# A change to a kernel

A Trainium2 kernel in Tile. Each change is traced through the code before it is run; then its result is given, and at the end why.

## The reference

~~~python
import math
import jax, jax.numpy as jnp
from jax import lax
import numpy as np
D_MODEL = 1024
BATCH = 1
SEQ = 512
DEPTH = 2
N_A = DEPTH // 2
N_B = DEPTH - N_A
POOL_WINDOWS = (2, 4, 8, 16)
N_POOL_GROUPS = len(POOL_WINDOWS)
GROUP_CH = D_MODEL // N_POOL_GROUPS
HEAD_DIM = 64
N_Q_HEADS = D_MODEL // HEAD_DIM
N_KV_HEADS = 4
Q_PER_KV = N_Q_HEADS // N_KV_HEADS
WINDOW = 128
BLOCK = 128
ROPE_THETA = 10000.0
ATTN_SCALE = 1.0 / math.sqrt(HEAD_DIM)
NEG_INF = -1e30
D_FF = 2816
CONV_WIDTH = 3
RMS_EPS = 1e-6
kernel_name = "yoco_pool_swa_sink_hybrid"
def rms_norm(x, g):
    xf = x.astype(jnp.float32)
    y = xf * lax.rsqrt(jnp.mean(xf * xf, axis=-1, keepdims=True) + RMS_EPS)
    return (y * g.astype(jnp.float32)).astype(x.dtype)
def pool_mixer(h, w_pool, scale):
    B, S, D = h.shape
    hf = h.astype(jnp.float32)
    csum = jnp.concatenate([jnp.zeros((B, 1, D), jnp.float32), jnp.cumsum(hf, axis=1)], axis=1)
    t = jnp.arange(1, S + 1)
    diffs = []
    for gi, w in enumerate(POOL_WINDOWS):
        sl = slice(gi * GROUP_CH, (gi + 1) * GROUP_CH)
        lo = jnp.maximum(t - w, 0)
        cnt = jnp.minimum(t, w).astype(jnp.float32)
        mean = (csum[:, 1:, sl] - csum[:, lo, sl]) / cnt[None, :, None]
        diffs.append(mean - hf[..., sl])
    d = jnp.stack(diffs, axis=2).astype(h.dtype)
    y = jnp.einsum('bsgc,gcd->bsgd', d, w_pool).reshape(B, S, D)
    return y * scale
def conv_glu_ffn(h, w_in, conv_w, conv_b, w_out):
    S = h.shape[1]
    u = h @ w_in
    up = jnp.pad(u, ((0, 0), (CONV_WIDTH - 1, 0), (0, 0)))
    u = sum(conv_w[k] * up[:, k:k + S] for k in range(CONV_WIDTH)) + conv_b
    gate, val = jnp.split(u, 2, axis=-1)
    return (jax.nn.gelu(gate, approximate=True) * val) @ w_out
def rope(x, cos, sin):
    xf = x.astype(jnp.float32)
    x1, x2 = jnp.split(xf, 2, axis=-1)
    return jnp.concatenate([x1 * cos - x2 * sin, x2 * cos + x1 * sin], axis=-1).astype(x.dtype)
def rope_tables(positions):
    inv_freq = 1.0 / (ROPE_THETA ** (jnp.arange(0, HEAD_DIM, 2, dtype=jnp.float32) / HEAD_DIM))
    ang = positions.astype(jnp.float32)[..., None] * inv_freq
    return jnp.cos(ang)[:, :, None, :], jnp.sin(ang)[:, :, None, :]
def band_blocks(t):
    B, S = t.shape[:2]
    nb = S // BLOCK
    tb = t.reshape(B, nb, BLOCK, N_KV_HEADS, HEAD_DIM)
    prev = jnp.pad(tb, ((0, 0), (1, 0), (0, 0), (0, 0), (0, 0)))[:, :-1]
    return jnp.concatenate([prev, tb], axis=2).astype(jnp.float32)
def swa_sink_attention(q, kk, vv, sinks):
    B, S = q.shape[:2]
    nb = S // BLOCK
    qb = q.reshape(B, nb, BLOCK, N_KV_HEADS, Q_PER_KV, HEAD_DIM).astype(jnp.float32) * ATTN_SCALE
    s = jnp.einsum('bnqhgd,bnkhd->bnhgqk', qb, kk)
    qi = jnp.arange(BLOCK)[:, None]
    kj = jnp.arange(2 * BLOCK)[None, :]
    rel = BLOCK + qi - kj
    blk = jnp.arange(nb)[:, None, None]
    valid = (rel >= 0) & (rel < WINDOW) & (blk * BLOCK + kj - BLOCK >= 0)
    s = jnp.where(valid[None, :, None, None], s, NEG_INF)
    sink = sinks.astype(jnp.float32).reshape(N_KV_HEADS, Q_PER_KV)[None, None, :, :, None, None]
    m = jnp.maximum(jnp.max(s, axis=-1, keepdims=True), sink)
    p = jnp.exp(s - m)
    denom = jnp.sum(p, axis=-1) + jnp.exp(sink - m)[..., 0]
    o = jnp.einsum('bnhgqk,bnkhd->bnhgqd', p, vv) / denom[..., None]
    o = o.transpose(0, 1, 4, 2, 3, 5).reshape(B, S, N_Q_HEADS * HEAD_DIM)
    return o.astype(q.dtype)
def setup_inputs(seed: int = 0) -> dict:
    key = jax.random.key(seed)
    ks = jax.random.split(key, 20)
    f32 = jnp.float32
    D, F = D_MODEL, D_FF
    HQD, HKVD = N_Q_HEADS * HEAD_DIM, N_KV_HEADS * HEAD_DIM
    def gain(k, shape):
        return 1.0 + 0.05 * jax.random.normal(k, shape, f32)
    x = jax.random.normal(ks[0], (BATCH, SEQ, D), f32)
    positions = jnp.broadcast_to(jnp.arange(SEQ, dtype=jnp.int32)[None, :], (BATCH, SEQ))
    return {
        "x": x,
        "positions": positions,
        "mix_pre_g": gain(ks[1], (DEPTH, D)),
        "mix_post_g": gain(ks[2], (DEPTH, D)),
        "pool_w": jax.random.normal(ks[3], (N_A, N_POOL_GROUPS, GROUP_CH, GROUP_CH), f32) * GROUP_CH ** -0.5,
        "pool_scale": 1.0 + 0.1 * jax.random.normal(ks[4], (N_A, D), f32),
        "kv_norm_g": gain(ks[5], (D,)),
        "w_kv": jax.random.normal(ks[6], (D, 2 * HKVD), f32) * D ** -0.5,
        "w_q": jax.random.normal(ks[7], (N_B, D, HQD), f32) * D ** -0.5,
        "w_o": jax.random.normal(ks[8], (N_B, HQD, D), f32) * HQD ** -0.5,
        "sinks": jax.random.normal(ks[9], (N_B, N_Q_HEADS), f32),
        "ffn_pre_g": gain(ks[10], (DEPTH, D)),
        "ffn_post_g": gain(ks[11], (DEPTH, D)),
        "ffn_w_in": jax.random.normal(ks[12], (DEPTH, D, 2 * F), f32) * D ** -0.5,
        "ffn_conv_w": jax.random.normal(ks[13], (DEPTH, CONV_WIDTH, 2 * F), f32) * CONV_WIDTH ** -0.5,
        "ffn_conv_b": 0.01 * jax.random.normal(ks[14], (DEPTH, 2 * F), f32),
        "ffn_w_out": jax.random.normal(ks[15], (DEPTH, F, D), f32) * F ** -0.5,
    }
def reference(x, positions, mix_pre_g, mix_post_g, pool_w, pool_scale, kv_norm_g, w_kv,
              w_q, w_o, sinks, ffn_pre_g, ffn_post_g, ffn_w_in, ffn_conv_w, ffn_conv_b, ffn_w_out):
    B, S, D = x.shape
    cos, sin = rope_tables(positions)
    kk = vv = None
    for layer in range(DEPTH):
        h = rms_norm(x, mix_pre_g[layer])
        if layer < N_A:
            m = pool_mixer(h, pool_w[layer], pool_scale[layer])
        else:
            if layer == N_A:
                hkv = rms_norm(x, kv_norm_g)
                kv = (hkv @ w_kv).reshape(B, S, 2, N_KV_HEADS, HEAD_DIM)
                k_shared = rope(kv[:, :, 0], cos, sin)
                kk, vv = band_blocks(k_shared), band_blocks(kv[:, :, 1])
            j = layer - N_A
            q = rope((h @ w_q[j]).reshape(B, S, N_Q_HEADS, HEAD_DIM), cos, sin)
            m = swa_sink_attention(q, kk, vv, sinks[j]) @ w_o[j]
        x = x + rms_norm(m, mix_post_g[layer])
        f = conv_glu_ffn(rms_norm(x, ffn_pre_g[layer]), ffn_w_in[layer], ffn_conv_w[layer],
                         ffn_conv_b[layer], ffn_w_out[layer])
        x = x + rms_norm(f, ffn_post_g[layer])
    return x
_drawn_inputs = setup_inputs
def setup_inputs(seed=0):
    import zlib
    import numpy as np
    out = dict(_drawn_inputs(seed))
    spreads = {}
    factors = {'sinks': 2.681, 'ffn_conv_b': 3.54}
    for name, (base, spread) in spreads.items():
        noise = np.random.default_rng([zlib.crc32(name.encode()), seed]).standard_normal(out[name].shape)
        drawn = base * np.exp(spread * noise) if base else spread * noise
        out[name] = __import__('jax').numpy.asarray(drawn.astype(out[name].dtype))
    for name, factor in factors.items():
        out[name] = (out[name] * factor).astype(out[name].dtype)
    return out
~~~

## The kernel

This version passes the check below.

~~~python
import math
from contextlib import ExitStack
import numpy as np
import concourse.bass as bass
import concourse.tile as tile
from concourse import mybir
F32 = mybir.dt.float32
F32R = mybir.dt.float32r
I32 = mybir.dt.int32
AF = mybir.ActivationFunctionType
ALU = mybir.AluOpType
PSUM = bass.MemoryType.PSUM
P = 128
S = 512
D = 1024
NB = S // P
KC = D // P
FF = 2816
NF = FF // P
NH = 16
NKV = 4
HD = 64
WINDOWS = (2, 4, 8, 16)
EPS = 1e-6
SCALE = 1.0 / math.sqrt(HD)
NEG = -1e30
THETA = 10000.0
U_POOL = 0
U_IN = (1, 44)
U_OUT = (23, 66)
U_K, U_V, U_Q, U_O = 34, 35, 36, 40
N_UNITS = 77
N_SLOTS = 4
C_ID = 0
C_GAIN = 128
C_LATE = C_GAIN + 24
C_MASK = C_LATE
C_FREQ = C_MASK + 256
C_CONV = C_FREQ + 32
C_END = C_CONV + 2 * 44 * 4
EDGE = max(WINDOWS)
TWO_PI = 2.0 * math.pi
MAGIC = 12582912.0
def _pieces(v, bits, n):
    out = []
    for _ in range(n - 1):
        q = 2.0 ** (math.floor(math.log2(v)) + 1 - bits)
        c = math.floor(v / q) * q
        out.append(c)
        v -= c
    out.append(float(np.float32(v)))
    return out
def build(nc, tc, ctx, a, out):
    ctx_mix = ExitStack()
    pw = ctx.enter_context(tc.tile_pool(name="pw", bufs=N_SLOTS))
    pc = ctx.enter_context(tc.tile_pool(name="pc", bufs=1))
    ps = ctx.enter_context(tc.tile_pool(name="ps", bufs=8, space=PSUM))
    def bank(name):
        return ps.tile([P, 512], F32, tag="ps", name=name)
    warm = pc.tile([P, P], F32, tag="t4", name="warm", bufs=3)
    nc.vector.memset(warm, 1.0)
    row = pc.tile([P, D], F32, tag="bc", name="row", bufs=2)
    nc.vector.memset(row, 0.0)
    nc.sync.dma_start(row[0:1], a["pool_scale"])
    x = [pc.tile([P, D], F32, tag="x", name=f"x{b}", bufs=4) for b in range(NB)]
    for h in range(2):
        nc.sync.dma_start(x[0][:, h * 512 : (h + 1) * 512], a["x"][0][:, h * 512 : (h + 1) * 512])
    cst = pc.tile([P, C_END], F32, tag="cst", name="cst")
    nc.sync.dma_start(cst[:, :C_LATE], a["cst"][:, :C_LATE])
    ident = cst[:, C_ID : C_ID + P]
    mask = cst[:, C_MASK : C_MASK + 256]
    freq = cst[:, C_FREQ : C_FREQ + 32]
    def gain_col(which, kc):
        o = C_GAIN + which * KC + kc
        return cst[:, o : o + 1]
    def conv_col(l, ch, k):
        o = C_CONV + (l * 44 + ch) * 4 + k
        return cst[:, o : o + 1]
    mhalf = pc.tile([P, 1], F32, tag="mhalf", name="mhalf")
    nc.gpsimd.memset(mhalf, -0.5)
    raws, slots = {}, {}
    def load(i):
        if i in raws or i >= N_UNITS:
            return
        r = pw.tile([P, 2048], F32, tag="raw", name=f"raw{i}", bufs=2)
        nc.sync.dma_start(r, a["ws"][i])
        raws[i] = r
    def scale(i, q):
        load(i)
        o = C_GAIN + (1 if i >= U_Q else 2) * KC + 2 * q
        r3 = raws[i][:, q * 512 : (q + 1) * 512].rearrange("p (k c) -> p k c", k=2)
        nc.gpsimd.tensor_tensor(r3, r3, cst[:, o : o + 2].unsqueeze(2).to_broadcast([P, 2, 256]), ALU.mult)
    deferred = []
    def piece(i, q, low=None, defer=False):
        if q == 0:
            load(i)
            slots[i] = (pw.tile([P, 2048], F32R, tag="wh", name=f"wh{i}"), pw.tile([P, 2048], F32R, tag="wl", name=f"wl{i}"))
        s = slice(q * 512, (q + 1) * 512)
        r, hi, lo = raws[i][:, s], slots[i][0][:, s], slots[i][1][:, s]
        nc.scalar.copy(hi, r)
        def rest():
            (low or nc.vector).tensor_tensor(lo, r, hi.bitcast(F32), ALU.subtract)
            if q == 3:
                for k in (1, 2):
                    load(i + k)
        if defer:
            deferred.append(rest)
        else:
            rest()
    def split(i):
        if i in slots or i >= N_UNITS:
            return
        load(i)
        r = raws[i]
        if U_K <= i < U_O:
            for q in range(4):
                scale(i, q)
            for q in range(4):
                piece(i, q)
            return
        hi = pw.tile([P, 2048], F32R, tag="wh", name=f"wh{i}")
        lo = pw.tile([P, 2048], F32R, tag="wl", name=f"wl{i}")
        for h in range(2):
            s = slice(h * 1024, (h + 1) * 1024)
            nc.scalar.copy(hi[:, s], r[:, s])
            nc.vector.tensor_tensor(lo[:, s], r[:, s], hi[:, s].bitcast(F32), ALU.subtract)
        slots[i] = (hi, lo)
        for k in (1, 2):
            load(i + k)
    def ahead(i):
        for k in range(i, i + N_SLOTS):
            split(k)
    def bcast_row(ap, name):
        t = pc.tile([P, D], F32, tag="bc", name=name, bufs=2)
        nc.sync.dma_start(t, ap.partition_broadcast(P))
        return t
    def rstd_of(src, junk, name):
        ss = pc.tile([P, 4], F32, tag="ss", name=f"ss_{name}", bufs=6)
        for h in range(2):
            nc.scalar.activation(junk[:, h * 512 : (h + 1) * 512], src[h], AF.Square, scale=1.0 / math.sqrt(D),
                                 accum_out=ss[:, h : h + 1])
        nc.gpsimd.tensor_scalar(ss[:, 0:1], ss[:, 0:1], EPS, None, ALU.add)
        nc.gpsimd.tensor_tensor(ss[:, 2:3], ss[:, 0:1], ss[:, 1:2], ALU.add)
        nc.gpsimd.tensor_tensor(ss[:, 3:4], ss[:, 2:3], mhalf, ALU.pow)
        return ss[:, 3:4]
    def halves(t):
        return [t[:, h * 512 : (h + 1) * 512] for h in range(2)]
    def post_norm(b, acc, grow, name, store=None):
        t = pc.tile([P, D], F32, tag="t4", name=f"pt_{name}{b}", bufs=3)
        r = rstd_of(acc, t, f"p_{name}{b}")
        gs, ts_, xs = halves(grow), halves(t), halves(x[b])
        for h in range(2):
            nc.vector.tensor_tensor(ts_[h], acc[h], gs[h], ALU.mult)
        for h in range(2):
            nc.vector.scalar_tensor_tensor(xs[h], ts_[h], r, xs[h], ALU.mult, ALU.add)
            if store is not None:
                nc.sync.dma_start(store[b][:, h * 512 : (h + 1) * 512], xs[h])
    def pre_norm(b, grow, name):
        xn = pc.tile([P, D], F32, tag="t4", name=f"xn_{name}{b}", bufs=3)
        r = rstd_of(halves(x[b]), xn, f"n_{name}{b}")
        for h in range(2):
            o, i = halves(xn)[h], halves(x[b])[h]
            if grow is None:
                nc.vector.tensor_scalar(o, i, r, None, ALU.mult)
            else:
                nc.vector.scalar_tensor_tensor(o, i, r, halves(grow)[h], ALU.mult, ALU.mult)
        return xn
    def new_xT(name):
        h = pc.tile([P, NB, KC, P], F32R, tag="xTh", name=f"xTh_{name}")
        l = pc.tile([P, NB, KC, P], F32R, tag="xTl", name=f"xTl_{name}")
        return h, l
    def transpose_in(b, xn, xT, name):
        for h in range(2):
            pt = bank(f"tr_{name}{b}{h}")
            for k in range(4):
                kc = h * 4 + k
                nc.tensor.transpose(pt[:, k * P : (k + 1) * P], xn[:, kc * P : (kc + 1) * P], ident)
            hi = xT[0][:, b, h * 4 : (h + 1) * 4, :].rearrange("p k t -> p (k t)")
            lo = xT[1][:, b, h * 4 : (h + 1) * 4, :].rearrange("p k t -> p (k t)")
            nc.scalar.copy(hi, pt)
            nc.vector.tensor_tensor(lo, pt, hi.bitcast(F32), ALU.subtract)
    def mm3(acc, ah, al, bh, bl, first, last):
        nc.tensor.matmul(acc, ah, bh, start=first, stop=False)
        nc.tensor.matmul(acc, ah, bl, start=False, stop=False)
        nc.tensor.matmul(acc, al, bh, start=False, stop=last)
    xT = new_xT("f0")
    pm = ctx_mix.enter_context(tc.tile_pool(name="mix", bufs=1, reuse_waits="tile"))
    band = pm.tile([P, 4, 2 * P + EDGE], F32, tag="band", name="band")
    nc.sync.dma_start(band, a["band"])
    nc.sync.dma_start(x[1], a["x"][1])
    load(U_POOL)
    nc.sync.dma_start(x[2], a["x"][2])
    nc.sync.dma_start(x[3], a["x"][3])
    post_row = bcast_row(a["mix_post_g"][0], "mpost0")
    load(U_IN[0])
    pre_row = bcast_row(a["ffn_pre_g"][0], "fpre0")
    load(U_IN[0] + 1)
    nc.sync.dma_start(cst[:, C_LATE:], a["cst"][:, C_LATE:])
    scale_row = [bank(f"scale_row{h}") for h in range(2)]
    scratch = bank("scratch")
    def keep_busy(n):
        for _ in range(n):
            nc.tensor.matmul(scratch[:, :P], warm, warm, start=True, stop=True)
    keep_busy(13)
    wp = pm.tile([P, 8, 256], F32, tag="wp", name="wp")
    xns, xnf = {}, {}
    def mix_norm(b):
        xm = pm.tile([P, D], F32, tag="xm", name=f"xm{b}", bufs=NB)
        r = rstd_of(halves(x[b]), xm, f"m{b}")
        for h in range(2):
            nc.vector.tensor_scalar(halves(xm)[h], halves(x[b])[h], r, None, ALU.mult)
        xns[b] = xm
    def mix_weights():
        pr = raws[U_POOL]
        for c in range(8):
            g = c // 2
            nc.vector.scalar_tensor_tensor(wp[:, c, :], pr[:, c * 256 : (c + 1) * 256], gain_col(0, c),
                                           scale_row[g // 2][:, (g % 2) * 256 : (g % 2 + 1) * 256], ALU.mult, ALU.mult)
    def mix_pool(b):
        d = pm.tile([P, D], F32, tag="d", name=f"d{b}", bufs=2)
        for h in range(2):
            pd = bank(f"pd{b}{h}")
            for k in range(4):
                c = h * 4 + k
                g = c // 2
                cs = slice(c * P, (c + 1) * P)
                o = pd[:, k * P : (k + 1) * P]
                if b == 0:
                    nc.tensor.matmul(o, xns[b][:, cs], band[:, g, P + EDGE :], start=True, stop=True)
                else:
                    nc.tensor.matmul(o, xns[b][:, cs], band[:, g, :P], start=True, stop=False)
                    nc.tensor.matmul(o[:, :EDGE], xns[b - 1][:, cs], band[:, g, P : P + EDGE], start=False, stop=True)
            nc.scalar.copy(d[:, h * 512 : (h + 1) * 512], pd)
        return d
    def mix_map(b, d):
        acc = [bank(f"my{b}{h}") for h in range(2)]
        for g in range(4):
            o = acc[g // 2][:, (g % 2) * 256 : (g % 2) * 256 + 256]
            for k in range(2):
                c = g * 2 + k
                nc.tensor.matmul(o, d[:, c * P : (c + 1) * P], wp[:, c, :], start=k == 0, stop=k == 1)
        return acc
    def mix_post(b, acc):
        post_norm(b, acc, post_row, "m0")
    def mix_pre(b):
        xnf[b] = pre_norm(b, pre_row, "f0")
    def mix_T(b):
        transpose_in(b, xnf[b], xT, "f0")
    def low(i, q):
        piece(i, q, nc.gpsimd)
    u0, u1 = U_IN[0], U_IN[0] + 1
    mix_norm(0)
    mix_norm(1)
    d0 = mix_pool(0)
    for h in range(2):
        nc.tensor.matmul(scale_row[h], warm, row[:, h * 512 : (h + 1) * 512], start=True, stop=True)
    mix_weights()
    mix_norm(2)
    d1 = mix_pool(1)
    mix_norm(3)
    acc0 = mix_map(0, d0)
    mix_post(0, acc0)
    acc1 = mix_map(1, d1)
    low(u0, 0)
    mix_pre(0)
    low(u0, 1)
    mix_post(1, acc1)
    d2 = mix_pool(2)
    low(u0, 2)
    mix_T(0)
    mix_pre(1)
    low(u0, 3)
    acc2 = mix_map(2, d2)
    low(u1, 0)
    mix_post(2, acc2)
    d3 = mix_pool(3)
    mix_T(1)
    low(u1, 1)
    mix_pre(2)
    low(u1, 2)
    acc3 = mix_map(3, d3)
    mix_post(3, acc3)
    low(u1, 3)
    mix_pre(3)
    def start0():
        yield 0, (0, 2)
        mix_T(2)
        yield 1, (0, 2), (0,)
        mix_T(3)
        ctx_mix.close()
        yield 1, (0, 2), (1,)
        ahead(U_IN[0])
        rope_tables()
        yield 0, (2, 4)
        yield 1, (2, 4)
    sin_t = pc.tile([P, NB, 32], F32, tag="sin", name="sin_t")
    cos_t = pc.tile([P, NB, 32], F32, tag="cos", name="cos_t")
    def rope_tables():
        posi = pc.tile([P, NB], I32, tag="posi", name="posi")
        nc.sync.dma_start(posi, a["pos"])
        posf = pc.tile([P, NB], F32, tag="posf", name="posf")
        nc.vector.tensor_copy(posf, posi)
        rp = pc.tile([P, 4, NB, 32], F32, tag="t4", name="rope_tmp", bufs=3)
        ang, n, nh, r = (rp[:, i] for i in range(4))
        for b in range(NB):
            nc.vector.tensor_scalar(ang[:, b, :], freq, posf[:, b : b + 1], None, ALU.mult)
        nc.vector.tensor_scalar(n, ang, 1.0 / TWO_PI, MAGIC, ALU.mult, ALU.add)
        nc.vector.tensor_scalar(n, n, MAGIC, None, ALU.subtract)
        nc.vector.tensor_scalar(nh, n, 2.0 ** -11, MAGIC, ALU.mult, ALU.add)
        nc.vector.tensor_scalar(nh, nh, MAGIC, 2.0 ** 11, ALU.subtract, ALU.mult)
        nc.vector.tensor_tensor(n, n, nh, ALU.subtract)
        pieces = _pieces(TWO_PI, 11, 4)
        src = ang
        for c in pieces:
            nc.vector.scalar_tensor_tensor(r, nh, -c, src, ALU.mult, ALU.add)
            src = r
        for c in pieces:
            nc.vector.scalar_tensor_tensor(r, n, -c, r, ALU.mult, ALU.add)
        pi_f = 3.1415925
        nc.vector.tensor_scalar(r, r, pi_f, -pi_f, ALU.min, ALU.max)
        nc.scalar.activation(sin_t, r, AF.Sin)
        nc.vector.scalar_tensor_tensor(ang, r, -1.0, r, ALU.mult, ALU.max)
        nc.vector.tensor_scalar(ang, ang, -1.0, math.pi / 2, ALU.mult, ALU.add)
        nc.scalar.activation(cos_t, ang, AF.Sin)
    def up(l, xT, j, accs, blks, sides=(0, 1)):
        hi, lo = slots[U_IN[l] + j]
        hi4 = hi.rearrange("p (k s c) -> p k s c", k=KC, s=2)
        lo4 = lo.rearrange("p (k s c) -> p k s c", k=KC, s=2)
        if j not in accs:
            accs[j] = [bank(f"u{l}_{j}_{s}") for s in range(2)]
        b0, b1 = blks
        for s in sides:
            o = accs[j][s][:, b0 * P : b1 * P].rearrange("p (b t) -> p b t", t=P)
            for k in range(KC):
                mm3(o, hi4[:, k, s, :], lo4[:, k, s, :],
                    xT[0][:, b0:b1, k, :], xT[1][:, b0:b1, k, :], k == 0, k == KC - 1)
    def ffn_start(l, xT, parts):
        accs = {}
        for j, *part in parts:
            up(l, xT, j, accs, *part)
        return accs
    def ffn(l, xT, accs, post_row, then):
        with tc.tile_pool(name=f"ffn{l}", bufs=1, reuse_waits="tile") as pf:
            g32 = pf.tile([P, NF, S], F32, tag="g32", name=f"g32_{l}")
            def conv(u, ch, name):
                t = pf.tile([P, S], F32, tag="t" + name, name=f"t{name}_{l}_{ch}", bufs=2)
                nc.scalar.activation(t, u, AF.Identity, bias=conv_col(l, ch, 3), scale=conv_col(l, ch, 2))
                nc.vector.scalar_tensor_tensor(t[:, 1:], u[:, : S - 1], conv_col(l, ch, 1), t[:, 1:], ALU.mult, ALU.add)
                nc.vector.scalar_tensor_tensor(t[:, 2:], u[:, : S - 2], conv_col(l, ch, 0), t[:, 2:], ALU.mult, ALU.add)
                return t
            def act(j):
                tg = conv(accs[j][0], j, "g")
                nc.scalar.activation(tg, tg, AF.Gelu_apprx_tanh)
                tv = conv(accs[j][1], NF + j, "v")
                nc.vector.tensor_tensor(g32[:, j, :], tg, tv, ALU.mult)
            gs = {}
            def gsplit(f):
                if f in gs or f >= NF:
                    return
                h = pf.tile([P, S], F32R, tag="gh", name=f"gh_{l}_{f}", bufs=4)
                o = pf.tile([P, S], F32R, tag="gl", name=f"gl_{l}_{f}", bufs=4)
                nc.scalar.copy(h, g32[:, f, :])
                nc.vector.tensor_tensor(o, g32[:, f, :], h.bitcast(F32), ALU.subtract)
                gs[f] = (h, o)
            for j in range(NF):
                if j >= len(accs):
                    up(l, xT, j, accs, (0, NB))
                if j == NF - 1:
                    for f in range(3):
                        gsplit(f)
                act(j)
                ahead(U_IN[l] + j)
            acc = {}
            def down(f, b, h):
                hi, lo = slots[U_OUT[l] + f // 2]
                hi3 = hi.rearrange("p (f n) -> p f n", f=2)
                lo3 = lo.rearrange("p (f n) -> p f n", f=2)
                if b not in acc:
                    acc[b] = [bank(f"dn{l}_{b}_{i}") for i in range(2)]
                gh, gl = gs[f]
                bs = slice(b * P, (b + 1) * P)
                ns = slice(h * 512, (h + 1) * 512)
                mm3(acc[b][h], gh[:, bs], gl[:, bs], hi3[:, f % 2, ns], lo3[:, f % 2, ns], f == 0, f == NF - 1)
            NT = 4
            for f in range(NF - NT):
                gsplit(f + 3)
                for b in range(NB):
                    for h in range(2):
                        down(f, b, h)
                ahead(U_OUT[l] + f // 2)
            gsplit(NF - 1)
            ahead(U_OUT[l] + (NF - NT) // 2)
            xn = {}
            for b in range(NB):
                for h in range(2):
                    for f in range(NF - NT, NF):
                        down(f, b, h)
                post_norm(b, acc[b], post_row, f"f{l}", None if then else out)
                if then:
                    if b > 0:
                        to_attention(b - 1, xn[b - 1])
                    xn[b] = pre_norm(b, None, "a")
        return xn
    accs = ffn_start(0, xT, start0())
    post_row = bcast_row(a["ffn_post_g"][0], "fpost0")
    nxt = {}
    def to_attention(b, xn):
        if "xT" not in nxt:
            nxt["xT"] = new_xT("a")
        transpose_in(b, xn, nxt["xT"], "a")
    xna = ffn(0, xT, accs, post_row, True)
    xTa = nxt["xT"]
    with tc.tile_pool(name="att", bufs=1, reuse_waits="tile") as pa:
        kT = [pa.tile([P, NKV, S], F32R, tag=f"kT{i}", name=f"kT{i}") for i in range(2)]
        V = [pa.tile([P, NB, 256], F32R, tag=f"V{i}", name=f"V{i}") for i in range(2)]
        sink = pa.tile([P, NH], F32, tag="sink", name="sink")
        nc.sync.dma_start(sink, a["sinks"][0].partition_broadcast(P))
        nsink = pa.tile([P, NH], F32, tag="nsink", name="nsink")
        nc.gpsimd.tensor_scalar(nsink, sink, -1.0, None, ALU.mult)
        def proj(u, b, name):
            hi, lo = slots[u]
            hi3 = hi.rearrange("p (k c) -> p k c", k=KC)
            lo3 = lo.rearrange("p (k c) -> p k c", k=KC)
            acc = bank(name)
            for k in range(KC):
                mm3(acc[:, 0:256], xTa[0][:, b, k, :], xTa[1][:, b, k, :], hi3[:, k, :], lo3[:, k, :], k == 0, k == KC - 1)
            return acc
        def rotate(acc, b, name):
            q4 = acc[:, 0:256].rearrange("p (h s c) -> p h s c", h=4, s=2)
            A = pa.tile([P, 4, 2, 32], F32, tag="rA", name=f"rA_{name}", bufs=2)
            B = pa.tile([P, 4, 2, 32], F32, tag="rB", name=f"rB_{name}", bufs=2)
            q8 = acc[:, 0:256].rearrange("p (h c) -> p h c", c=32)
            cb = cos_t[:, b, :].unsqueeze(1).to_broadcast([P, 8, 32])
            sb = sin_t[:, b, :].unsqueeze(1).to_broadcast([P, 8, 32])
            nc.vector.tensor_tensor(A.rearrange("p h s c -> p (h s) c"), q8, cb, ALU.mult)
            nc.vector.tensor_tensor(B.rearrange("p h s c -> p (h s) c"), q8, sb, ALU.mult)
            nc.gpsimd.tensor_tensor(A[:, :, 0, :], A[:, :, 0, :], B[:, :, 1, :], ALU.subtract)
            nc.gpsimd.tensor_tensor(A[:, :, 1, :], A[:, :, 1, :], B[:, :, 0, :], ALU.add)
            return A.rearrange("p h s c -> p h (s c)")
        def k_block(b):
            R = rotate(proj(U_K, b, f"kp{b}"), b, f"k{b}")
            st = pa.tile([P, 4, 2, HD], F32, tag="st", name=f"kst{b}", bufs=3)
            nc.scalar.copy(st, R.unsqueeze(2).to_broadcast([P, 4, 2, HD]))
            return st
        def k_T(b, st):
            pt = bank(f"kt{b}")
            for h in range(4):
                nc.tensor.transpose(pt[:, h * P : (h + 1) * P], st[:, h, :, :].rearrange("p s c -> p (s c)"), ident)
            hi, lo = (kT[i][:, :, b * P : (b + 1) * P] for i in range(2))
            pv = pt.rearrange("p (h t) -> p h t", h=4)
            nc.scalar.copy(hi, pv)
            nc.vector.tensor_tensor(lo, pv, hi.bitcast(F32), ALU.subtract)
        def v_block(b):
            acc = proj(U_V, b, f"vp{b}")
            nc.scalar.copy(V[0][:, b, :], acc[:, 0:256])
            nc.vector.tensor_tensor(V[1][:, b, :], acc[:, 0:256], V[0][:, b, :].bitcast(F32), ALU.subtract)
        def q_proj(g, b):
            return proj(U_Q + g, b, f"qp{g}{b}")
        def q_parts(g, b, R):
            st = pa.tile([P, 4, 2, HD], F32R, tag="st", name=f"qst{g}{b}", bufs=3)
            nc.scalar.copy(st[:, :, 0, :], R)
            return st
        def q_low(st, R):
            nc.gpsimd.tensor_tensor(st[:, :, 1, :], R, st[:, :, 0, :].bitcast(F32), ALU.subtract)
        def q_T(g, b, st):
            pt = bank(f"qt{g}{b}")
            for h in range(4):
                nc.tensor.transpose(pt[:, h * P : (h + 1) * P],
                                    st[:, h, :, :].rearrange("p s c -> p (s c)").bitcast(F32), ident)
            qT = pa.tile([P, 512], F32R, tag="qT", name=f"qT{g}{b}", bufs=2)
            nc.scalar.copy(qT, pt)
            return qT
        def scores(g, b, qT, between):
            nk = 1 if b == 0 else 2
            w = nk * P
            ks = slice((b + 1 - nk) * P, (b + 1) * P)
            mk_ = mask[:, 256 - w :]
            Pt = pc.tile([P, 4, 256], F32, tag="t4", name=f"P{g}{b}", bufs=3)
            st = pa.tile([P, 3, 4], F32, tag="stat", name=f"stat{g}{b}", bufs=3)
            nm, dn, ex = st[:, 0, :], st[:, 1, :], st[:, 2, :]
            sps = [bank(f"s{g}{b}{hp}") for hp in range(2)]
            for hp in range(2):
                sp = sps[hp]
                for i in range(2):
                    h = hp * 2 + i
                    o = sp[:, i * 256 : i * 256 + w]
                    q = qT[:, h * P : (h + 1) * P]
                    nc.tensor.matmul(o, q, kT[0][:, g, ks], start=True, stop=False)
                    nc.tensor.matmul(o, q, kT[1][:, g, ks], start=False, stop=True)
            for hp in range(2):
                sp = sps[hp]
                if hp == 1:
                    between()
                for i in range(2):
                    h = hp * 2 + i
                    hh = g * 4 + h
                    nc.vector.tensor_tensor_reduce(
                        out=Pt[:, h, 0:w], in0=sp[:, i * 256 : i * 256 + w], in1=mk_, scale=-SCALE,
                        scalar=nsink[:, hh : hh + 1], op0=ALU.add, op1=ALU.min, accum_out=nm[:, h : h + 1])
                    nc.scalar.activation(Pt[:, h, 0:w], Pt[:, h, 0:w], AF.Exp, bias=nm[:, h : h + 1],
                                         scale=-1.0, accum_out=dn[:, h : h + 1])
            nc.gpsimd.tensor_tensor(ex, nm, sink[:, g * 4 : g * 4 + 4], ALU.add)
            return Pt, st, w
        def sink_exp(st):
            nc.scalar.activation(st[:, 2, :], st[:, 2, :], AF.Exp)
        def add_sink(st):
            nc.gpsimd.tensor_tensor(st[:, 1, :], st[:, 1, :], st[:, 2, :], ALU.add)
        def normalise(Pt, st, w):
            dn = st[:, 1, :]
            nc.vector.reciprocal(dn, dn)
            for h in range(4):
                eng = nc.gpsimd if h == 3 else nc.vector
                eng.tensor_scalar(Pt[:, h, 0:w], Pt[:, h, 0:w], dn[:, h : h + 1], None, ALU.mult)
        def p_T(g, b, Pt):
            nk = 1 if b == 0 else 2
            res = []
            for i in range(nk):
                pt = bank(f"pT{g}{b}{i}")
                for h in range(4):
                    nc.tensor.transpose(pt[:, h * P : (h + 1) * P], Pt[:, h, i * P : (i + 1) * P], ident)
                hi = pa.tile([P, 512], F32R, tag="PTh", name=f"PTh{g}{b}{i}", bufs=4)
                lo = pa.tile([P, 512], F32R, tag="PTl", name=f"PTl{g}{b}{i}", bufs=4)
                nc.scalar.copy(hi, pt)
                nc.vector.tensor_tensor(lo, pt, hi.bitcast(F32), ALU.subtract)
                res.append((hi, lo))
            return res
        o32 = {}
        def pv(g, b, PT):
            nk = len(PT)
            acc = bank(f"pv{g}{b}")
            cs = slice((g // 2) * P, (g // 2 + 1) * P)
            for i in range(nk):
                kb = b + 1 - nk + i
                mm3(acc, V[0][:, kb, cs], V[1][:, kb, cs], PT[i][0], PT[i][1], i == 0, i == nk - 1)
            key = (g // 2, b)
            if key not in o32:
                o32[key] = pa.tile([P, 512], F32, tag="o32", name=f"o32_{g // 2}{b}", bufs=8)
            rs = slice((g % 2) * HD, (g % 2 + 1) * HD)
            nc.scalar.copy(o32[key][rs], acc[rs])
        kst = {}
        to_attention(2, xna[2])
        kst[0] = k_block(0)
        kst[1] = k_block(1)
        to_attention(3, xna[3])
        v_block(0)
        k_T(0, kst[0])
        v_block(1)
        k_T(1, kst[1])
        split(U_Q)
        tab = pa.tile([P, 1], F32, tag="tab", name="tab")
        nc.scalar.activation(tab, mhalf, AF.Exp)
        kst[2] = k_block(2)
        v_block(2)
        split(U_Q + 1)
        kst[3] = k_block(3)
        v_block(3)
        acc, xnf = {}, {}
        def o_split(pair, b):
            t = o32[pair, b]
            if pair:
                hi, lo = (pa.tile([P, 512], F32R, tag=n, name=f"{n}o{b}", bufs=4) for n in ("PTh", "PTl"))
            else:
                hl = pc.tile([P, D], F32R, tag="bc", name=f"o_parts{b}", bufs=2)
                hi, lo = halves(hl)
            nc.scalar.copy(hi, t)
            nc.vector.tensor_tensor(lo, t, hi.bitcast(F32), ALU.subtract)
            return hi, lo
        def o_proj(pair, b, o, hs=(0, 1)):
            hi, lo = o
            for h in hs:
                if pair == 0:
                    acc.setdefault(b, []).append(bank(f"op{b}{h}"))
                for i in range(4):
                    wh, wl = slots[U_O + pair * 2 + i // 2]
                    ns = slice((i % 2) * 1024 + h * 512, (i % 2) * 1024 + (h + 1) * 512)
                    mm3(acc[b][h], hi[:, i * P : (i + 1) * P], lo[:, i * P : (i + 1) * P], wh[:, ns], wl[:, ns],
                        pair == 0 and i == 0, pair == 1 and i == 3)
        steps = [(g, b) for g in range(NKV) for b in range(NB)]
        rot, qst, qTs, Ps, PTs = {}, {}, {}, {}, {}
        n_s = len(steps)
        todo = [[(U_Q + 2 + i // 4, i % 4)] for i in range(8)]
        todo += [[(U_O + i // 2, i % 2 * 2), (U_O + i // 2, i % 2 * 2 + 1)] for i in range(8)]
        fill = {n_s - 1: (1, 1), n_s: (2, 0), n_s + 1: (2, 1)}
        fill_late = {n_s - 3: [(0, 0), (0, 1)], n_s - 2: [(1, 0)], n_s + 2: [(3, 0), (3, 1)]}
        early = {n_s - 6: 0, n_s - 5: 1, n_s - 2: 2, n_s: 3}
        os = {}
        def q_rot(i):
            g, b = steps[i]
            return rotate(rot[i], b, f"q{g}{b}")
        rot[0] = q_proj(*steps[0])
        R = q_rot(0)
        qst[0] = q_parts(*steps[0], R)
        q_low(qst[0], R)
        rot[1] = q_proj(*steps[1])
        R = q_rot(1)
        qst[1] = q_parts(*steps[1], R)
        q_low(qst[1], R)
        rot[2] = q_proj(*steps[2])
        qTs[0] = q_T(*steps[0], qst[0])
        k_T(2, kst[2])
        k_T(3, kst[3])
        scale(*todo[0][0])
        for i in range(n_s + 3):
            if i + 2 < n_s:
                R = q_rot(i + 2)
            if i < n_s:
                for k, t in enumerate(todo[i]):
                    piece(*t, nc.gpsimd if k and i < n_s - 3 else nc.vector, defer=True)
                def between():
                    if i + 1 < n_s:
                        qTs[i + 1] = q_T(*steps[i + 1], qst[i + 1])
                    if i + 2 < n_s:
                        qst[i + 2] = q_parts(*steps[i + 2], R)
                Ps[i] = scores(*steps[i], qTs[i], between)
            if 0 <= i - 1 < n_s:
                add_sink(Ps[i - 1][1])
            if i + 1 < n_s and todo[i + 1][0][0] < U_O:
                scale(*todo[i + 1][0])
            if i + 2 < n_s:
                q_low(qst[i + 2], R)
            if 0 <= i - 1 < n_s:
                normalise(*Ps[i - 1])
            if i < n_s:
                deferred.pop(0)()
            if 0 <= i - 2 < n_s:
                PTs[i - 2] = p_T(*steps[i - 2], Ps[i - 2][0])
            if i < n_s:
                sink_exp(Ps[i][1])
            if i in early:
                os[0, early[i]] = o_split(0, early[i])
            if i in fill:
                o_proj(0, fill[i][0], os[0, fill[i][0]], (fill[i][1],))
            if 0 <= i - 3 < n_s:
                pv(*steps[i - 3], PTs[i - 3])
            if i + 3 < n_s:
                rot[i + 3] = q_proj(*steps[i + 3])
            for b, h in fill_late.get(i, ()):
                o_proj(0, b, os[0, b], (h,))
            while deferred:
                deferred.pop(0)()
        post_row = bcast_row(a["mix_post_g"][1], "mpost1")
        pre_row = bcast_row(a["ffn_pre_g"][1], "fpre1")
        xT = new_xT("f1")
        for b in range(NB):
            os[1, b] = o_split(1, b)
        u0, u1 = U_IN[1], U_IN[1] + 1
        for b in range(NB):
            u = (u0, u1)[b // 2]
            o_proj(1, b, os[1, b])
            post_norm(b, acc[b], post_row, "m1")
            low(u, b % 2 * 2)
            if b > 0:
                transpose_in(b - 1, xnf[b - 1], xT, "f1")
            xnf[b] = pre_norm(b, pre_row, "f1")
            low(u, b % 2 * 2 + 1)
    def start1():
        transpose_in(2, xnf[2], xT, "f1")
        yield 0, (0, 2)
        transpose_in(3, xnf[3], xT, "f1")
        ahead(U_IN[1])
        yield 1, (0, 2)
        yield 0, (2, 4)
        yield 1, (2, 4)
    post_row = bcast_row(a["ffn_post_g"][1], "fpost1")
    accs = ffn_start(1, xT, start1())
    ffn(1, xT, accs, post_row, False)
def _band():
    s = np.arange(P)[:, None]
    t = np.arange(P)[None, :]
    out = []
    for w in WINDOWS:
        inside = (s <= t) & (s > t - w)
        diag = np.where(inside, 1.0 / w, 0.0) - (s == t)
        sub = np.where(s - P > t - w, 1.0 / w, 0.0)
        first = np.where(inside, 1.0 / np.minimum(t + 1, w), 0.0) - (s == t)
        out.append(np.concatenate([diag, sub[:, :EDGE], first], axis=1))
    return np.stack(out, axis=1).astype(np.float32)
def _constants():
    qi = np.arange(P)[:, None]
    kj = np.arange(2 * P)[None, :]
    rel = P + qi - kj
    mask = np.where((rel >= 0) & (rel < P), 0.0, NEG).astype(np.float32)
    freq = np.float32(1.0) / np.power(np.float32(THETA), np.arange(0, HD, 2, dtype=np.float32) / np.float32(HD))
    freq = np.broadcast_to(freq.astype(np.float32), (P, HD // 2))
    return np.eye(P, dtype=np.float32), mask, freq
def _layout(i):
    def cols(v):
        return v.reshape(KC, P).T
    conv = np.concatenate([i["ffn_conv_w"], i["ffn_conv_b"][:, None]], axis=1)
    conv = conv.reshape(2, 4, 2 * NF, P).transpose(3, 0, 2, 1).reshape(P, -1)
    ident, mask, freq = _constants()
    gains = [cols(i["mix_pre_g"][0]), cols(i["mix_pre_g"][1]), cols(i["kv_norm_g"])]
    cst = np.concatenate([ident] + gains + [mask, freq, conv], axis=1)
    def w_in(l):
        return i["ffn_w_in"][l].reshape(KC, P, 2, NF, P).transpose(3, 1, 0, 2, 4).reshape(NF, P, 2048)
    def w_out(l):
        return i["ffn_w_out"][l].reshape(NF // 2, 2, P, D).transpose(0, 2, 1, 3).reshape(NF // 2, P, 2048)
    def rows(w):
        return w.reshape(KC, P, -1, 256).transpose(2, 1, 0, 3).reshape(-1, P, 2048)
    w_o = i["w_o"][0].reshape(2, 2, 4, HD, D).transpose(0, 2, 1, 3, 4).reshape(4, 2, P, D)
    w_o = w_o.transpose(0, 2, 1, 3).reshape(4, P, 2048)
    pool = i["pool_w"][0].reshape(8, P, 256).transpose(1, 0, 2).reshape(1, P, 2048)
    ws = np.concatenate([pool, w_in(0), w_out(0), rows(i["w_kv"]), rows(i["w_q"][0]), w_o, w_in(1), w_out(1)])
    return {
        "x": i["x"].reshape(NB, P, D),
        "pos": i["positions"].reshape(NB, P).T,
        "cst": cst,
        "band": _band(),
        "ws": ws,
        "pool_scale": i["pool_scale"],
        "mix_post_g": i["mix_post_g"],
        "ffn_pre_g": i["ffn_pre_g"],
        "ffn_post_g": i["ffn_post_g"],
        "sinks": i["sinks"],
    }
ORDERED = {mybir.EngineType.PE, mybir.EngineType.Activation, mybir.EngineType.DVE, mybir.EngineType.Pool}
def kernel(**inputs):
    import concourse.bacc as bacc
    from concourse.bass_utils import run_bass_kernel_spmd
    nc = bacc.Bacc("TRN2", target_bir_lowering=False, num_devices=1, dynamic_dma_scratch_size=1024)
    arrays, aps = {}, {}
    for name, v in _layout({k: np.asarray(v) for k, v in inputs.items()}).items():
        v = np.ascontiguousarray(v)
        arrays[f"in_{name}_dram"] = v
        aps[name] = nc.dram_tensor(f"in_{name}_dram", v.shape, mybir.dt.from_np(v.dtype), kind="ExternalInput").ap()
    out = nc.dram_tensor("out_0_dram", (NB, P, D), F32, kind="ExternalOutput").ap()
    with tile.TileContext(nc, schedule_with_timeline_sim=True) as tc:
        with ExitStack() as ctx, tc.manual_schedule(engines=ORDERED):
            build(nc, tc, ctx, aps, out)
    r = run_bass_kernel_spmd(nc, [arrays], core_ids=[0])
    return np.asarray(r.results[0]["out_0_dram"]).reshape(1, S, D)
~~~

## The check

Each version is built for the chip and then run in the instruction-level simulator with its race detector on. The run must end, and the outputs must be finite and agree with the reference within bounds. A version can fail by a data race, a semaphore race, a deadlock, NaN or inf, wrong values, a read of memory that it has not written, or a refusal by the build. The simulator fills memory that was never written with NaN and refuses most reads of bytes that still belong to an earlier tile. Tile gives a tile its slot at its first write; tiles of one tag take their slots in the order in which the code first writes them, while other ready work may be reordered; a deadlock over slots is found when the kernel is built.

## Change 1, to the kernel above

~~~diff
--- before.py
+++ after.py
@@ -39,6 +39,7 @@
 C_CONV = C_FREQ + 32
 C_END = C_CONV + 2 * 44 * 4
 EDGE = max(WINDOWS)
+STEP = P - EDGE
 TWO_PI = 2.0 * math.pi
 MAGIC = 12582912.0
 def _pieces(v, bits, n):
@@ -185,14 +186,23 @@
         nc.tensor.matmul(acc, al, bh, start=False, stop=last)
     xT = new_xT("f0")
     pm = ctx_mix.enter_context(tc.tile_pool(name="mix", bufs=1, reuse_waits="tile"))
-    band = pm.tile([P, 4, 2 * P + EDGE], F32, tag="band", name="band")
-    nc.sync.dma_start(band, a["band"])
-    nc.sync.dma_start(x[1], a["x"][1])
+    band = pm.tile([P, 4, P + STEP], F32, tag="band", name="band")
+    nc.sync.dma_start(band[:, :, :P], a["band"][:, :, :P])
+    rows = a["x"].rearrange("b p d -> (b p) d")
+    tiles = [x[0]] + [pm.tile([P, D], F32, tag="xo", name=f"xo{k}", bufs=3) for k in (1, 2, 3)] + [x[3]]
+    spans = [(0, 0, P)] + [(EDGE, STEP * k + EDGE, STEP) for k in (1, 2, 3)] + [(4 * STEP + P - S, 4 * STEP + EDGE, S - 4 * STEP - EDGE)]
+    def load_tile(k):
+        nc.sync.dma_start(tiles[k], rows[STEP * k : STEP * k + P])
+    load_tile(1)
+    nc.sync.dma_start(band[:, :, P:], a["band"][:, :, P:])
     load(U_POOL)
-    nc.sync.dma_start(x[2], a["x"][2])
+    load_tile(2)
+    load_tile(3)
     nc.sync.dma_start(x[3], a["x"][3])
     post_row = bcast_row(a["mix_post_g"][0], "mpost0")
+    nc.sync.dma_start(x[1], a["x"][1])
     load(U_IN[0])
+    nc.sync.dma_start(x[2], a["x"][2])
     pre_row = bcast_row(a["ffn_pre_g"][0], "fpre0")
     load(U_IN[0] + 1)
     nc.sync.dma_start(cst[:, C_LATE:], a["cst"][:, C_LATE:])
@@ -204,41 +214,36 @@
     keep_busy(13)
     wp = pm.tile([P, 8, 256], F32, tag="wp", name="wp")
     xns, xnf = {}, {}
-    def mix_norm(b):
-        xm = pm.tile([P, D], F32, tag="xm", name=f"xm{b}", bufs=NB)
-        r = rstd_of(halves(x[b]), xm, f"m{b}")
+    def mix_norm(k):
+        xm = pm.tile([P, D], F32, tag="xm", name=f"xm{k}", bufs=3)
+        r = rstd_of(halves(tiles[k]), xm, f"m{k}")
         for h in range(2):
-            nc.vector.tensor_scalar(halves(xm)[h], halves(x[b])[h], r, None, ALU.mult)
-        xns[b] = xm
+            nc.vector.tensor_scalar(halves(xm)[h], halves(tiles[k])[h], r, None, ALU.mult)
+        xns[k] = xm
     def mix_weights():
         pr = raws[U_POOL]
         for c in range(8):
             g = c // 2
             nc.vector.scalar_tensor_tensor(wp[:, c, :], pr[:, c * 256 : (c + 1) * 256], gain_col(0, c),
                                            scale_row[g // 2][:, (g % 2) * 256 : (g % 2 + 1) * 256], ALU.mult, ALU.mult)
-    def mix_pool(b):
-        d = pm.tile([P, D], F32, tag="d", name=f"d{b}", bufs=2)
+    d = pm.tile([P, 8, S], F32, tag="d", name="d")
+    def mix_pool(k):
+        col, t, n = spans[k]
+        col += P - EDGE if k else 0
         for h in range(2):
-            pd = bank(f"pd{b}{h}")
-            for k in range(4):
-                c = h * 4 + k
-                g = c // 2
-                cs = slice(c * P, (c + 1) * P)
-                o = pd[:, k * P : (k + 1) * P]
-                if b == 0:
-                    nc.tensor.matmul(o, xns[b][:, cs], band[:, g, P + EDGE :], start=True, stop=True)
-                else:
-                    nc.tensor.matmul(o, xns[b][:, cs], band[:, g, :P], start=True, stop=False)
-                    nc.tensor.matmul(o[:, :EDGE], xns[b - 1][:, cs], band[:, g, P : P + EDGE], start=False, stop=True)
-            nc.scalar.copy(d[:, h * 512 : (h + 1) * 512], pd)
-        return d
-    def mix_map(b, d):
+            pd = bank(f"pd{k}{h}")
+            for c in range(4):
+                cc = h * 4 + c
+                nc.tensor.matmul(pd[:, c * n : (c + 1) * n], xns[k][:, cc * P : (cc + 1) * P],
+                                 band[:, cc // 2, col : col + n], start=True, stop=True)
+            nc.scalar.copy(d[:, h * 4 : (h + 1) * 4, t : t + n], pd[:, : 4 * n].rearrange("p (c t) -> p c t", c=4))
+    def mix_map(b):
         acc = [bank(f"my{b}{h}") for h in range(2)]
         for g in range(4):
             o = acc[g // 2][:, (g % 2) * 256 : (g % 2) * 256 + 256]
             for k in range(2):
                 c = g * 2 + k
-                nc.tensor.matmul(o, d[:, c * P : (c + 1) * P], wp[:, c, :], start=k == 0, stop=k == 1)
+                nc.tensor.matmul(o, d[:, c, b * P : (b + 1) * P], wp[:, c, :], start=k == 0, stop=k == 1)
         return acc
     def mix_post(b, acc):
         post_norm(b, acc, post_row, "m0")
@@ -251,34 +256,36 @@
     u0, u1 = U_IN[0], U_IN[0] + 1
     mix_norm(0)
     mix_norm(1)
-    d0 = mix_pool(0)
+    mix_pool(0)
     for h in range(2):
         nc.tensor.matmul(scale_row[h], warm, row[:, h * 512 : (h + 1) * 512], start=True, stop=True)
     mix_weights()
     mix_norm(2)
-    d1 = mix_pool(1)
+    mix_pool(1)
     mix_norm(3)
-    acc0 = mix_map(0, d0)
+    acc0 = mix_map(0)
     mix_post(0, acc0)
-    acc1 = mix_map(1, d1)
+    mix_pool(2)
+    mix_norm(4)
+    acc1 = mix_map(1)
     low(u0, 0)
     mix_pre(0)
     low(u0, 1)
     mix_post(1, acc1)
-    d2 = mix_pool(2)
+    mix_pool(3)
     low(u0, 2)
     mix_T(0)
     mix_pre(1)
     low(u0, 3)
-    acc2 = mix_map(2, d2)
+    acc2 = mix_map(2)
     low(u1, 0)
     mix_post(2, acc2)
-    d3 = mix_pool(3)
+    mix_pool(4)
     mix_T(1)
     low(u1, 1)
     mix_pre(2)
     low(u1, 2)
-    acc3 = mix_map(3, d3)
+    acc3 = mix_map(3)
     mix_post(3, acc3)
     low(u1, 3)
     mix_pre(3)
@@ -670,10 +677,9 @@
     out = []
     for w in WINDOWS:
         inside = (s <= t) & (s > t - w)
-        diag = np.where(inside, 1.0 / w, 0.0) - (s == t)
-        sub = np.where(s - P > t - w, 1.0 / w, 0.0)
         first = np.where(inside, 1.0 / np.minimum(t + 1, w), 0.0) - (s == t)
-        out.append(np.concatenate([diag, sub[:, :EDGE], first], axis=1))
+        later = np.where(inside, 1.0 / w, 0.0) - (s == t)
+        out.append(np.concatenate([first, later[:, EDGE:]], axis=1))
     return np.stack(out, axis=1).astype(np.float32)
 def _constants():
     qi = np.arange(P)[:, None]
~~~

### Trace

1. Hunks in order.
 - Constant `STEP = P - EDGE`, 128 - 16 = 112.
 - `band` shrinks to [P, 4, 240] and loads in two DMAs. New tag `xo` has 3 slots of [128, 1024]. `tiles` and `spans` are new, and the loads of x[1], x[2], x[3] are reordered.
 - `mix_norm` indexes `tiles`; tag `xm` has 3 slots for 5 tiles.
 - `d` becomes one [P, 8, 512] tile. `mix_pool` does one matmul per chunk, over columns `col : col + n`. `mix_map(b)` reads token slices of `d`.
 - The call sequence gains `mix_pool(4)` and `mix_norm(4)`.
 - `_band` emits `[first, later[:, EDGE:]]`.

2. Shapes of the band. `first` has 128 columns and `later[:, EDGE:]` has 112, so the width is 240, which equals `P + STEP`. The DMA halves are columns 0..127 and 128..239, and together they write the whole tile. Column 128 + j holds the filter for local token 16 + j, so local token L of a later tile lives at column L + 112.

3. Rows of the tiles. `load_tile(k)` reads rows 112k..112k+127: k=1 gives 112..239, k=2 gives 224..351, k=3 gives 336..463. All are under 512. `tiles[0]` is x[0], rows 0..127. `tiles[4]` is x[3], rows 384..511. For L ≥ 16 and w ≤ 16, `s > t - w` needs s ≥ 1 at the lowest, so one tile holds the entire window. Dropping the second accumulating matmul is sound.

4. Spans by hand.
 - k=0: (0, 0, 128), col 0, tokens 0..127, the `first` filters. Correct.
 - k=1: (16, 128, 112). `col += P - EDGE` gives 128, so L = 16. The tile starts at row 112, and 112 + 16 = 128 = t. Correct.
 - k=2: t = 240, column 128, global 224 + 16 = 240. Correct.
 - k=3: t = 352, global 336 + 16 = 352. Correct.
 - k=4: first entry 4·112 + 128 - 512 = 64, t = 448 + 16 = 464, n = 512 - 448 - 16 = 48. col = 64 + 112 = 176.

5. Does column 176 match token 464? The last tile begins at row 384, so token 464 is local 80, and by step 2 its filter is at 80 + 112 = 192, ending at 240, exactly the width. The code takes 176..223, whose local tokens are 176 - 112 = 64 through 111. These are global tokens 448..495. Could the tile be something other than x[3]? `tiles = [x[0]] + [...] + [x[3]]`, and x[3] is loaded from `a["x"][3]`, so its base is 384. With a base of 400 the column would fit, but no such load exists. `d[:, :, 464:512]` therefore receives the pooled differences of tokens 448..495, shifted by 16 tokens.

6. Does anything later cancel the shift? `mix_map(3)` reads `d[:, c, 384:512]` as block 3 in order, and `post_norm` adds the result to x[3] partition by partition. Partitions 80..127 of the last block get another token's mixer output. The values stay finite. Inputs are random normals, so the wrong rows are essentially unrelated to the right ones. The mixer term is normalised by `rstd_of` to about unit size before it joins x, so the error there is of order one.

7. Does something stop the version earlier? Order of producers and readers for `d`: `mix_map(0)` reads 0..127 after pool 0. `mix_map(1)` reads 128..255 and needs pools 1 and 2; `mix_pool(2)` is called before it. `mix_map(2)` reads 256..383 and needs pools 2 and 3, both earlier. `mix_map(3)` needs pools 3 and 4, both earlier. Written tokens are 0..127, 128..239, 240..351, 352..463, 464..511, with no gap and no unwritten read.

8. Slots of `xm`: tile 3 reuses the slot of tile 0, whose readers are in `mix_pool(0)`, issued before `mix_norm(3)`. Tile 4 reuses that of tile 1, last read in `mix_pool(1)`, also before. `xo` has one slot per tile. No cycle shows.

9. The sync queue. `fpre0` is the third `bc` tile and needs `row` released by the `scale_row` matmuls. Those need only `warm` and `row`, and on the in-order PE they stand behind `mix_pool(0)`, which needs x[0], `cst`-free data and the first band DMA, all ahead in the queue. `load(U_IN[0] + 1)` needs raw0 freed by `mix_weights`, whose inputs are ahead too. x[1] and x[2] are issued before the `fpre0` load. No circular wait.

10. x[3] is now first written before x[1] and x[2], but tag `x` has four slots for four tiles, so no release is needed. `mix_norm(4)` reads x[3] before `mix_post(3)` rewrites it. x[1] and x[2] in HBM are only inputs, and their overlapping reads conflict with nothing.

11. PSUM. Four groups of n=112 take 448 fp32 columns, within one 512-column bank; n=48 takes 192. Each chunk is a single start/stop matmul on its own columns. By the Trainium skill's PSUM page a start clears only bits, not data, so earlier chunks remain. The ACT copy reads only `: 4 * n`. Likely rotation over 8 banks: `my01`, `pd20`, `pd21` take over banks of `scale_row` and `scratch`, whose uses are all earlier; `pd40` takes over `my10`, read by the earlier `mix_post(1)`. That closes.

12. Space. The mix pool is now 3840 + 12288 + 8192 + 12288 + 16384 = 52992 bytes. The later `ffn` pool is 45056 + 8192 + 16384 = 69632 bytes beside the same outer pools and already fits, so the mix pool fits.

13. Operands: `d[:, c, b * P : (b + 1) * P]` is a unit-step 128-column stationary operand, and the copy's output [P, 4, n] matches the rearranged input. GpSimd gains no PSUM operand.

14. Weighing: build, waits and initialisation look clean. The fault certain on every schedule is the band column for k=4, 176 where the tile base demands 192. The forecast is wrong values in tokens 464..511, carried on through attention and both feed-forward blocks.

Verdict before the run: it gives wrong values (chance of passing: 2 in 100).

### Result

The version gave wrong values.

~~~text
output 0 (1, 512, 1024): relative error 3.383e-01 (under 2e-2 is asked for); farthest at (0, 511, 361): -2.697403907775879 for 8.961204528808594
~~~

## Trying a fix

Step 5 found this fault. The relative error 3.383e-01 and the farthest element at token 511 fit its shifted tokens 464..511. The last entry of `spans` must give local token 80, so `4 * STEP + P - S` needs `+ EDGE`.

~~~diff
--- before.py
+++ after.py
@@ -191,5 +191,5 @@
     rows = a["x"].rearrange("b p d -> (b p) d")
     tiles = [x[0]] + [pm.tile([P, D], F32, tag="xo", name=f"xo{k}", bufs=3) for k in (1, 2, 3)] + [x[3]]
-    spans = [(0, 0, P)] + [(EDGE, STEP * k + EDGE, STEP) for k in (1, 2, 3)] + [(4 * STEP + P - S, 4 * STEP + EDGE, S - 4 * STEP - EDGE)]
+    spans = [(0, 0, P)] + [(EDGE, STEP * k + EDGE, STEP) for k in (1, 2, 3)] + [(4 * STEP + EDGE + P - S, 4 * STEP + EDGE, S - 4 * STEP - EDGE)]
     def load_tile(k):
         nc.sync.dma_start(tiles[k], rows[STEP * k : STEP * k + P])
~~~

The last entry becomes (80, 464, 48), so `col` is 192 and the slice is 192..239, ending at the band's width of 240. Its columns hold the filters of local tokens 80..127, global 464..511, and every window lies inside x[3]. The other spans are unchanged. Shapes, tiles, waits and space stay as in the version that ran to its end, so only a second value error hidden by this one could still fail. Chance of passing: 97 in 100.

The patched version passed the check.

The patched version passed, so the values agree with the reference within bounds in the simulator; it was not run on a chip. The patch cures the fault: the last tile's filter columns now name the tokens written to `d`. It adds no order and gives up nothing of the change. The formulas of the other `spans` entries are right, so no other place needs mending.

## Why change 1 failed

The deciding rule is that a filter's column must name the same token as its destination in `d`, counted from the base row of the tile that feeds it. It comes from the code. Before the change each block's filter columns and its columns of `d` both ran over the block's own 128 tokens, so no separate start could disagree.

A chip would be harmed too, since the wrong columns are fixed in the instructions; not run there.

The trace in hindsight. The forecast was right. Step 5 decided it, and step 6 showed that nothing downstream undoes the shift.

The numbers recount: the band is 240 wide, the destinations in `spans` cover tokens 0..511 without a gap, four chunks of 112 fill 448 columns, and the mix pool totals 52992 bytes. `pd40` does come eight banks after `my10`.

Step 11 has one false detail: it pairs banks in the order of the `bank()` calls, while a slot is given at the first write. `keep_busy` writes `scratch` first, then come `pd00`, `pd01` and only then the two `scale_row` banks. Eight first writes after `scratch` comes `my01`, after `pd00` comes `pd20` and after `pd01` comes `pd21`; `my10` and `my11` come eight first writes after the `scale_row` banks. Those uses are earlier too, so its conclusion stands. The clean run of the patched version settles, for build and simulator only, the doubts on `xm` slots, the sync queue, bank rotation and space in steps 8 to 12.

To carry over. When a blocked filter is re-tiled, compute for every tile, and separately for a last tile whose base is off the regular step, both the token its first filter column stands for and the token its destination names; regular middle tiles do not test the last entry's separate formula.
